# A change to a kernel

A Trainium2 kernel in Tile. Each change is traced through the code before it is run; then its result is given, and at the end why.

## The inputs

From the reference program:

~~~python
D_MODEL = 1024
BATCH = 1
SEQ = 512
DEPTH = 2
HEAD_DIM = 64
N_SLOTS = 8
DILATED_GROUPS = ((128, 1), (512, 4), (2048, 16))
N_GROUPS = len(DILATED_GROUPS)
HALF_SPAN = 64
BLK = 64
ATT_WIDTH = N_SLOTS * HEAD_DIM
QKV_WIDTH = N_GROUPS * 3 * ATT_WIDTH
ALIBI_MAX = 8.0
POOL_WINDOWS = (2, 4, 8, 16)
POOL_GROUP = 128
POOL_WIDTH = len(POOL_WINDOWS) * POOL_GROUP
IN_WIDTH = QKV_WIDTH + POOL_WIDTH + 2 * D_MODEL
D_FF = -(-8 * D_MODEL // (3 * 256)) * 256
ALPHA = (2 * DEPTH) ** 0.25
BETA = (8 * DEPTH) ** -0.25
LN_EPS = 1e-5
N_MOD = 6
kernel_name = "hybrid_dilated_attn_pool_deepnorm_adaln"
_drawn_inputs = setup_inputs
def setup_inputs(seed: int = 0) -> dict:
    key = jax.random.key(seed)
    ks = jax.random.split(key, 20)
    f32 = jnp.float32
    nrm = lambda k, shape, s: jax.random.normal(k, shape, f32) * s
    L = DEPTH
    return {
        "x": nrm(ks[0], (BATCH, SEQ, D_MODEL), 1.0),
        "c": nrm(ks[1], (BATCH, D_MODEL), 1.0),
        "w_ada": nrm(ks[2], (L, D_MODEL, N_MOD * D_MODEL), 0.2 * D_MODEL ** -0.5),
        "b_ada": nrm(ks[3], (L, N_MOD * D_MODEL), 0.01),
        "w_in": nrm(ks[4], (L, D_MODEL, IN_WIDTH), D_MODEL ** -0.5),
        "w_pool_mix": nrm(ks[5], (L, len(POOL_WINDOWS), POOL_GROUP, POOL_GROUP), POOL_GROUP ** -0.5),
        "pool_scale": 1.0 + nrm(ks[6], (L, POOL_WIDTH), 0.1),
        "w_att_out": nrm(ks[7], (L, ATT_WIDTH, D_MODEL), ATT_WIDTH ** -0.5),
        "w_pool_out": nrm(ks[8], (L, POOL_WIDTH, D_MODEL), POOL_WIDTH ** -0.5),
        "w_o": nrm(ks[9], (L, D_MODEL, D_MODEL), BETA * D_MODEL ** -0.5),
        "ln1_g": 1.0 + nrm(ks[10], (L, D_MODEL), 0.05),
        "ln1_b": nrm(ks[11], (L, D_MODEL), 0.02),
        "w_ffn_in": nrm(ks[12], (L, D_MODEL, 2 * D_FF), D_MODEL ** -0.5),
        "w_ffn_out": nrm(ks[13], (L, D_FF, D_MODEL), BETA * D_FF ** -0.5),
        "ln2_g": 1.0 + nrm(ks[14], (L, D_MODEL), 0.05),
        "ln2_b": nrm(ks[15], (L, D_MODEL), 0.02),
    }
def setup_inputs(seed=0):
    import zlib
    import numpy as np
    out = dict(_drawn_inputs(seed))
    spreads = {}
    factors = {'b_ada': 6.908}
    for name, (base, spread) in spreads.items():
        noise = np.random.default_rng([zlib.crc32(name.encode()), seed]).standard_normal(out[name].shape)
        drawn = base * np.exp(spread * noise) if base else spread * noise
        out[name] = __import__('jax').numpy.asarray(drawn.astype(out[name].dtype))
    for name, factor in factors.items():
        out[name] = (out[name] * factor).astype(out[name].dtype)
    return out
~~~

## The kernel

This version passes the check below.

~~~python
import math
from contextlib import ExitStack
import numpy as np
import concourse.bacc as bacc
import concourse.bass as bass
import concourse.tile as tile
from concourse import mybir
from concourse._compat import with_exitstack
from concourse.bass_utils import run_bass_kernel_spmd
F32 = mybir.dt.float32
F32R = mybir.dt.float32r
AF = mybir.ActivationFunctionType
ALU = mybir.AluOpType
D = 1024
S = 512
L = 2
HD = 64
NH = 8
NG = 3
RATES = (1, 4, 16)
SPAN = 64
ATT = NH * HD
WINDOWS = (2, 4, 8, 16)
DFF = 2816
P = 128
KD = D // P
KF = DFF // P
NT = S // P
ALPHA = (2 * L) ** 0.25
EPS = 1e-5
NEG = -1e30
NRES = 5
NW = 8
def slope(g, h):
    return 2.0 ** (-8.0 * (8 * g + h + 1) / 24.0)
class Net:
    def __init__(self, ctx, tc, a):
        self.tc = tc
        self.nc = tc.nc
        self.a = a
        pool = lambda name, bufs, **k: ctx.enter_context(tc.tile_pool(name=name, bufs=bufs, **k))
        self.cst = pool("cst", 1)
        self.sb = pool("sb", 1)
        self.ps = pool("ps", 1, space=bass.MemoryType.PSUM)
        self.dr = pool("dr", 1, space=bass.MemoryType.DRAM)
        self.n = 0
        self.plan = self.chunks()
        self.raws, self.ready = {}, {}
        self.pos = 0
        self.attn, self.ada, self.later = [], [], []
    def chunks(self):
        a, out = self.a, []
        res = lambda k: "w" if k < 4 else "g"
        for l in range(L):
            out += [(a["w_in"][l, k], res(k)) for k in range(KD)]
            out += [(a["w_in"][l, k], "w") for k in range(8, 12)]
            out += [(a["w_in"][l, k], "w") for k in range(36, 40)]
            out += [(a["w_in"][l, k], "w") for k in range(12, 36)]
            for m in range(8):
                if m % 2 == 0:
                    out.append((a["w_pool_out"][l, m // 2], "w"))
                out.append((a["w_in"][l, 48 + m], "w"))
            out += [(a["w_in"][l, 40 + m], "w") for m in range(8)]
            out += [(a["w_att_out"][l, m], "w") for m in range(4)]
            out += [(a["w_o"][l, k], res(k)) for k in range(KD)]
            out += [(a["w_ffn_in"][l, m], "w") for m in range(2 * KF)]
            out += [(a["w_ffn_out"][l, k], res(k - KF + NRES) if k >= KF - NRES else "w") for k in range(KF)]
        return out
    def prefetch(self, loads, splits):
        n = len(self.plan)
        for i in range(min(n, self.pos + loads)):
            if i not in self.raws and i not in self.ready:
                self.raws[i] = self.chunk(self.plan[i][0])
        for i in range(min(n, self.pos + splits)):
            if i not in self.ready:
                raw = self.raws.pop(i)
                if self.plan[i][1] == "w":
                    hi, lo = (self.t("w", [P, D], F32R, NW) for _ in range(2))
                else:
                    hi, lo = self.g([P, D], F32R), self.g([P, D], F32R)
                self.split(hi, lo, raw)
                self.ready[i] = (hi, lo)
    def weights(self, loads=4, splits=3):
        self.prefetch(max(loads, 1), max(splits, 1))
        w = self.ready[self.pos]
        self.ready[self.pos] = True
        self.pos += 1
        return w
    def defer(self, n, fn):
        self.later.append([n, fn])
    def slot(self):
        due, keep = [], []
        for e in self.later:
            e[0] -= 1
            (due if e[0] <= 0 else keep).append(e)
        self.later = keep
        for e in due:
            e[1]()
        self.attn = [g for g in self.attn if next(g, True) is None]
        while self.ada:
            if next(self.ada[0], True) is None:
                break
            self.ada.pop(0)
    def drain(self):
        while self.later or self.attn or self.ada:
            self.slot()
    def name(self, s):
        self.n += 1
        return f"{s}_{self.n}"
    def t(self, tag, shape, dt, bufs):
        return self.sb.tile(shape, dt, tag=tag, name=self.name(tag), bufs=bufs)
    def g(self, shape=(P, 2, S), dt=F32):
        return self.t("g", list(shape), dt, 25)
    def bank(self, tag="mm"):
        return self.ps.tile([P, S], F32, tag=tag, name=self.name(tag), bufs={"mm": 4, "s": 2, "pt": 2}[tag])
    def consts(self):
        nc, a = self.nc, self.a
        self.ident = self.cst.tile([P, P], F32, name="ident")
        self.ones = self.cst.tile([P, P], F32, name="ones")
        self.eps = self.cst.tile([P, 1], F32, name="eps")
        self.silc = self.cst.tile([P, KD], F32, name="silc")
        self.tab = self.cst.tile([P, 4, 256], F32, name="tab")
        self.qsc = self.cst.tile([P, 8], F32, name="qsc")
        self.edge = self.cst.tile([P, 4, 2, 8], F32, name="edge")
        self.bcol = self.cst.tile([P, L, 32], F32, name="bcol")
        self.pcol = self.cst.tile([P, L, 4], F32, name="pcol")
        self.mod = self.cst.tile([P, L, 32], F32, name="modc")
        nc.gpsimd.memset(self.ones, 1.0)
        nc.gpsimd.memset(self.eps, EPS)
        nc.scalar.dma_start(out=self.silc, in_=a["c"])
        nc.scalar.dma_start(out=self.ident, in_=a["k_ident"])
        nc.scalar.dma_start(out=self.bcol, in_=a["b_col"])
        nc.scalar.activation(self.silc, self.silc, AF.Silu)
        nc.vector.tensor_scalar(self.bcol.rearrange("p l (k e) -> p l k e", e=2)[:, :, :, 1], self.bcol.rearrange("p l (k e) -> p l k e", e=2)[:, :, :, 1], 1.0, None, op0=ALU.add)
    def more_consts(self):
        nc, a = self.nc, self.a
        nc.gpsimd.dma_start(out=self.qsc, in_=a["k_qsc"])
        nc.gpsimd.dma_start(out=self.tab, in_=a["k_tab"])
        nc.gpsimd.dma_start(out=self.edge, in_=a["k_edge"])
        nc.gpsimd.dma_start(out=self.pcol, in_=a["p_col"])
    def chunk(self, src):
        raw = self.t("raw", [P, D], F32, 4)
        self.nc.sync.dma_start(out=raw, in_=src)
        return raw
    def split(self, dst_hi, dst_lo, src):
        self.nc.scalar.copy(dst_hi, src)
        self.nc.vector.tensor_sub(dst_lo, src, dst_hi.bitcast(F32))
    def ada_acc(self, l, grp, ahead=True):
        nc = self.nc
        acc = self.t("acc", [P, 256], F32, 4)
        for c in range(2):
            raw = self.chunk(self.a["w_ada"][l, 2 * grp + c])
            if ahead:
                yield
            for kk in range(4):
                w, s = raw[:, kk * 256 : kk * 256 + 256], self.silc[:, 4 * c + kk : 4 * c + kk + 1]
                if c == 0 and kk == 0:
                    nc.vector.tensor_scalar(acc, w, s, None, op0=ALU.mult)
                else:
                    nc.vector.scalar_tensor_tensor(acc, w, s, acc, op0=ALU.mult, op1=ALU.add)
        if ahead:
            yield
        return acc
    def ada_cols(self, l, grp, ahead=True, tag="pt"):
        nc = self.nc
        acc = yield from self.ada_acc(l, grp, ahead)
        pb = self.bank(tag)
        for j in range(2):
            nc.tensor.matmul(pb[:, j : j + 1], lhsT=acc[:, j * P : j * P + P], rhs=self.ones[:, 0:1], start=True, stop=True)
        c = slice(2 * grp, 2 * grp + 2)
        self.last = nc.vector.tensor_add(self.mod[:, l, c], pb[:, 0:2], self.bcol[:, l, c])
    def mod_cols(self, l, which):
        for k in range(KD):
            yield from self.ada_cols(l, 8 * which + k)
    def mod_row(self, l, which, out):
        nc = self.nc
        row = self.g([P, D])
        out.append(row)
        nc.gpsimd.dma_start(out=row, in_=self.a["b_row"][l, which : which + 1, :].broadcast_to([P, D]))
        for q in range(4):
            acc = yield from self.ada_acc(l, 16 + 4 * which + q)
            pb = self.bank("pt")
            nc.tensor.matmul(pb[:, 0:256], lhsT=self.ones, rhs=acc, start=True, stop=True)
            r = row[:, q * 256 : q * 256 + 256]
            self.last = nc.vector.scalar_tensor_tensor(r, pb[:, 0:256], 1.0, r, op0=ALU.add, op1=ALU.add)
    def after(self, inst):
        info = mybir.DependencyInfo(mybir.DependencyClass.NoSync, mybir.DependencyReason.DATA)
        self.tc.add_manual_dep(inst.ins, self.last.ins.name, info, reason="banks")
    def mm3(self, out, whi, wlo, xhi, xlo, first, last):
        mm = self.nc.tensor.matmul
        mm(out, lhsT=whi, rhs=xhi, start=first, stop=False)
        mm(out, lhsT=whi, rhs=xlo, start=False, stop=False)
        mm(out, lhsT=wlo, rhs=xhi, start=False, stop=last)
    def proj(self, out, w, x, ks, woff=0, cols=slice(None)):
        hi, lo = w
        for i, k in enumerate(ks):
            o = woff + i * P
            xk = x(k)
            self.mm3(out[:, cols], hi[:, o : o + P], lo[:, o : o + P], xk[:, 0, cols], xk[:, 1, cols], i == 0, i == len(ks) - 1)
    def rstd(self, ss):
        nc = self.nc
        r = self.t("rs", [P, 1], F32, 4)
        ve = self.t("ve", [P, 1], F32, 4)
        tmp = self.t("nt", [P, 1], F32, 4)
        nc.scalar.activation(r, ss, AF.Sqrt, bias=self.eps, scale=1.0 / D)
        nc.vector.tensor_scalar(ve, ss, 1.0 / D, EPS, op0=ALU.mult, op1=ALU.add)
        nc.vector.reciprocal(r, r)
        nc.vector.scalar_tensor_tensor(tmp, r, ve, r, op0=ALU.mult, op1=ALU.mult)
        nc.vector.tensor_scalar(tmp, tmp, -0.5, 1.5, op0=ALU.mult, op1=ALU.add)
        nc.vector.tensor_mul(r, r, tmp)
        return r
    def stats(self, x, sm, junk):
        nc = self.nc
        nm = self.t("nm", [P, 1], F32, 4)
        ss = self.t("ss", [P, 1], F32, 4)
        nc.vector.tensor_scalar(nm, sm, -1.0 / D, None, op0=ALU.mult)
        nc.scalar.activation(junk, x, AF.Square, bias=nm, scale=1.0, accum_out=ss)
        return nm, self.rstd(ss)
    def norm0(self, x, sm):
        nc = self.nc
        hn = self.g([P, D])
        nm, r = self.stats(x, sm, hn)
        nc.vector.tensor_mul(nm, nm, r)
        nc.scalar.activation(hn, x, AF.Identity, bias=nm, scale=r)
        return hn
    def new_h(self):
        self.hA = [self.t("h", [P, 4, 2, S], F32R, 2) for _ in range(2)]
    def h(self, k):
        return self.hA[k // 4][:, k % 4]
    def h_from(self, hn, t, l, which):
        nc = self.nc
        for b in range(2):
            pb = self.bank("pt" if b else "s")
            for i in range(4):
                k = 4 * b + i
                nc.tensor.transpose(pb[:, i * P : i * P + P], hn[:, k * P : k * P + P], self.ident)
            tmp = self.t("q0", [P, 4, P], F32, 2)
            for i in range(4):
                m = 16 * which + 2 * (4 * b + i)
                sh, sc = self.mod[:, l, m : m + 1], self.mod[:, l, m + 1 : m + 2]
                src = pb[:, i * P : i * P + P]
                if b == 0:
                    nc.vector.tensor_scalar(tmp[:, i, :], src, sc, sh, op0=ALU.mult, op1=ALU.add)
                else:
                    nc.scalar.activation(tmp[:, i, :], src, AF.Identity, bias=sh, scale=sc)
            hh = self.hA[b]
            self.split(hh[:, :, 0, t * P : t * P + P], hh[:, :, 1, t * P : t * P + P], tmp)
    def first_h(self):
        nc = self.nc
        xin = self.a["x"].rearrange("(i r) d -> r i d", r=NT)
        hnT = [self.g([P, 2, S]) for _ in range(4)]
        for t in range(NT):
            x = self.g([P, D])
            nc.sync.dma_start(out=x, in_=xin[t])
            hn = self.g([P, D])
            sm = self.t("sm", [P, 1], F32, 4)
            nc.scalar.activation(hn, x, AF.Identity, accum_out=sm)
            nm, r = self.stats(x, sm, hn)
            nc.vector.tensor_scalar(hn, x, nm, r, op0=ALU.add, op1=ALU.mult)
            for b in range(2):
                pb = self.bank("pt" if b else "s")
                for i in range(4):
                    k = 4 * b + i
                    nc.tensor.transpose(pb[:, i * P : i * P + P], hn[:, k * P : k * P + P], self.ident)
                for i in range(2):
                    o = hnT[2 * b + i][:, :, t * P : t * P + P]
                    s = pb[:, i * 2 * P : (i + 1) * 2 * P].rearrange("p (a n) -> p a n", a=2)
                    if i == 0:
                        nc.vector.tensor_copy(o, s)
                    else:
                        nc.scalar.copy(o, s)
        return hnT
    def first_h_tile(self, hnT, k):
        nc = self.nc
        hh = self.h(k)
        src = hnT[k // 2][:, k % 2, :]
        nc.vector.tensor_scalar(src, src, self.mod[:, 0, 2 * k + 1 : 2 * k + 2], self.mod[:, 0, 2 * k : 2 * k + 1], op0=ALU.mult, op1=ALU.add)
        self.split(hh[:, 0, :], hh[:, 1, :], src)
    def values(self, l, hnT, pend):
        nc = self.nc
        self.vb = [self.g([P, 2, S]) for _ in range(NT)]
        w, pv = {}, {}
        def part(k, p, g):
            hh, tk, c = self.h(k), slice(p * P, p * P + P), slice(g * S, g * S + S)
            mm = nc.tensor.matmul
            mm(pv[p, g], lhsT=hh[:, 0, tk], rhs=w[k][0][:, c], start=k == 0, stop=False)
            mm(pv[p, g], lhsT=hh[:, 0, tk], rhs=w[k][1][:, c], start=False, stop=False)
            mm(pv[p, g], lhsT=hh[:, 1, tk], rhs=w[k][0][:, c], start=False, stop=k == KD - 1)
        def done(p, g):
            if (p + g) % 2:
                nc.vector.tensor_copy(self.vb[p][:, g, :], pv[p, g])
            else:
                nc.scalar.copy(self.vb[p][:, g, :], pv[p, g])
        if hnT is not None:
            first = [(p, g) for g in range(2) for p in range(NT)][:7]
            for (p, g), tag in zip(first, ["mm"] * 4 + ["s"] * 2 + ["pt"]):
                pv[p, g] = self.bank(tag)
            for k in range(KD):
                for _ in self.ada_cols(0, k, False):
                    pass
                self.first_h_tile(hnT, k)
                w[k] = self.weights(1, 1)
                for p, g in first:
                    part(k, p, g)
            for p, g in first:
                done(p, g)
            rest = [(3, 1)]
        else:
            for k in range(KD):
                w[k] = self.weights(1, 1)
            rest = [(p, g) for p in range(NT) for g in range(2)]
        for p, g in rest:
            pv[p, g] = self.bank()
            for k in range(KD):
                part(k, p, g)
            if g and pend:
                pend.pop(0)()
            done(p, g)
        self.vs = [self.g([P, 2, S]) for _ in range(3)]
        def shifted(j, vp):
            for b, tag in enumerate(("s", "pt")):
                sh = range(4) if b == 0 else range(4, 5)
                pt = self.bank(tag)
                for i, s in enumerate(sh):
                    nc.tensor.transpose(pt[:, i * P : i * P + P], vp[:, s].rearrange("d p i -> d (p i)"), self.ident)
                for i, s in enumerate(sh):
                    o = self.vs[s // 2][:, s % 2, j * P : j * P + P]
                    if i % 2:
                        nc.scalar.copy(o, pt[:, i * P : i * P + P])
                    else:
                        nc.vector.tensor_copy(o, pt[:, i * P : i * P + P])
        for j in range(4):
            self.slot()
            pb = self.bank()
            self.proj(pb, self.weights(), self.h, range(KD))
            self.defer(2, lambda j=j, vp=self.padded(pb): shifted(j, vp))
    def padded(self, pb):
        nc = self.nc
        vp = self.t("kp", [P, 5, 4, 32], F32, 2)
        src = pb.rearrange("d (p i) -> d p i", p=4)
        nc.gpsimd.memset(vp[:, 0, :, 0:16], 0.0)
        nc.gpsimd.memset(vp[:, 4, :, 16:32], 0.0)
        for p in range(4):
            mid = src[:, p, 16:112].rearrange("d (s i) -> d s i", s=3)
            if p % 2:
                nc.scalar.copy(vp[:, 1:4, p], mid)
            else:
                nc.vector.tensor_copy(vp[:, 1:4, p], mid)
        nc.scalar.copy(vp[:, 0, :, 16:32], src[:, :, 0:16])
        nc.vector.tensor_copy(vp[:, 4, :, 0:16], src[:, :, 112:128])
        return vp
    def qk(self, l, j):
        nc = self.nc
        out = {}
        qk1 = self.g([P, 2, S])
        qk2 = self.g([P, 2, S])
        dst = {"q0": self.t("q0", [P, S], F32, 2), "q1": qk1[:, 0], "k1": qk1[:, 1], "q2": qk2[:, 0], "k2": qk2[:, 1]}
        for i, nm in enumerate(("q0", "k0", "q1", "k1", "q2", "k2")):
            self.slot()
            pb = self.bank()
            self.proj(pb, self.weights(), self.h, range(KD))
            if nm == "k0":
                out[nm] = self.padded(pb)
            else:
                out[nm] = dst[nm]
                if nm[0] == "q":
                    c = j if nm == "q0" else 4 + j
                    o, i = dst[nm], pb
                    if nm == "q0":
                        o = o.rearrange("d (t p i) -> d p t i", t=4, p=4)
                        i = i.rearrange("d (p t i) -> d p t i", p=4, t=4)
                    nc.scalar.activation(o, i, AF.Copy, scale=self.qsc[:, c : c + 1])
                else:
                    nc.vector.tensor_copy(dst[nm], pb)
        return out
    def attention(self, j, x, res):
        nc = self.nc
        st = self.t("st", [P, 2, 4, 2, 2], F32, 2)
        sta = self.t("sta", [P, 4, 2, 2], F32, 2)
        pr, ptr, pvs = {}, {}, {}
        def scores(blk):
            s, tt = divmod(blk, 2)
            pr[blk] = self.g([P, 2, 2, 256])
            sc = [self.bank("s") for _ in range(2)]
            for ti in range(2):
                t = 2 * tt + ti
                for h in range(2):
                    hs = slice(64 * h, 64 * h + 64)
                    o = sc[h][:, ti * 256 : ti * 256 + 256]
                    tk = slice(t * P, t * P + P)
                    if s == 0:
                        k = x["k0"][hs, t : t + 2].rearrange("d b p i -> d (b p i)")
                        nc.tensor.matmul(o, lhsT=x["q0"][hs, tk], rhs=k, start=True, stop=True)
                    else:
                        nc.tensor.matmul(o[:, 0:P], lhsT=x["q1"][hs, tk], rhs=x["k1"][hs, tk], start=True, stop=True)
                        nc.tensor.matmul(o[:, P : 2 * P], lhsT=x["q2"][hs, tk], rhs=x["k2"][hs, tk], start=True, stop=True)
            for ti in range(2):
                t = 2 * tt + ti
                for h in range(2):
                    if s == 0:
                        tb, acc = (0 if t == 0 else 2 if t == 3 else 1), sta[:, t, h]
                    else:
                        tb, acc = 3, st[:, 1, t, h]
                    o = pr[blk][:, h, ti]
                    nc.vector.tensor_tensor_reduce(
                        out=o, in0=sc[h][:, ti * 256 : ti * 256 + 256], in1=self.tab[:, tb], op0=ALU.add, op1=ALU.min,
                        scale=-slope(s, 2 * j + h), scalar=3e38, accum_out=acc[:, 0:1],
                    )
                    nc.scalar.activation(o, o, AF.Exp, bias=acc[:, 0:1], scale=-1.0, accum_out=acc[:, 1:2])
        def transposes(blk):
            ptr[blk] = self.g([P, 2, S])
            for h in range(2):
                pt = self.bank("pt")
                for ti in range(2):
                    for b in range(2):
                        c = (2 * ti + b) * P
                        nc.tensor.transpose(pt[:, c : c + P], pr[blk][:, h, ti, b * P : b * P + P], self.ident)
                if h:
                    nc.vector.tensor_copy(ptr[blk][:, h], pt)
                else:
                    nc.scalar.copy(ptr[blk][:, h], pt)
        def values(blk):
            s, tt = divmod(blk, 2)
            if tt == 0:
                pvs[s] = self.bank()
            pv = pvs[s]
            for ti in range(2):
                t = 2 * tt + ti
                for b in range(2):
                    for h in range(2):
                        hd = (2 * j + h) * HD
                        c = (2 * ti + b) * P
                        rhs = ptr[blk][:, h, c : c + P]
                        if s == 0:
                            o = pv[64 * h : 64 * h + 64].rearrange("d (p i) -> d p i", p=4)[:, :, 32 * t : 32 * t + 32]
                            rhs = rhs.rearrange("k (p i) -> k p i", p=4)
                            v = self.vs[(t + b) // 2][:, (t + b) % 2, hd : hd + HD]
                        else:
                            o = pv[64 * h : 64 * h + 64, t * P : t * P + P]
                            v = self.vb[t][:, b, hd : hd + HD]
                        nc.tensor.matmul(o, lhsT=v, rhs=rhs, start=b == 0, stop=b == 1)
        def exchange():
            d1 = self.dr.tile([4, 4, 32, 4], F32, tag="d1", name=self.name("d1"), bufs=2)
            sv = sta.rearrange("q t h e -> q t (h e)")
            for p in range(4):
                nc.gpsimd.dma_start(out=d1[p].rearrange("t i e -> i t e"), in_=sv[32 * p : 32 * p + 32])
            nc.gpsimd.dma_start(out=st[:, 0].rearrange("q p h e -> q p (h e)"), in_=d1.rearrange("p t i e -> (t i) p e"))
        wt = self.t("wt", [P, 2, 2, 4], F32, 2)
        def weigh():
            nmn = self.t("nmn", [P, 4, 2], F32, 2)
            es = self.t("es", [P, 2, 2, 4], F32, 2)
            z = self.t("z1", [P, 2, 4], F32, 2)
            nc.vector.tensor_tensor(nmn, st[:, 0, :, :, 0], st[:, 1, :, :, 0], op=ALU.min)
            for s in range(2):
                nc.vector.tensor_sub(wt[:, s], nmn.rearrange("q p h -> q h p"), st[:, s, :, :, 0].rearrange("q p h -> q h p"))
            nc.scalar.activation(wt, wt, AF.Exp)
            for s in range(2):
                nc.vector.tensor_mul(es[:, s], wt[:, s], st[:, s, :, :, 1].rearrange("q p h -> q h p"))
            nc.vector.tensor_add(z, es[:, 0], es[:, 1])
            nc.vector.reciprocal(z, z)
            for s in range(2):
                nc.vector.tensor_mul(wt[:, s], wt[:, s], z)
        def spread():
            pt = self.bank("pt")
            nc.tensor.transpose(pt[0:16, 0:P], wt.rearrange("q s h p -> q (s h p)"), self.ident)
            wr = self.t("wr", [16, P], F32, 2)
            nc.vector.tensor_copy(wr, pt[0:16, 0:P])
            d2 = self.dr.tile([2, 2, S], F32, tag="d2", name=self.name("d2"), bufs=2)
            nc.gpsimd.dma_start(out=d2.rearrange("s h (p i) -> (s h p) i", p=4), in_=wr)
            wb = self.g([P, 2, S])
            for h in range(2):
                nc.gpsimd.dma_start(out=wb[64 * h : 64 * h + 64], in_=d2[:, h][None].broadcast_to([64, 2, S]))
            return wb
        def combine(wb):
            for s in range(2):
                nc.vector.tensor_mul(wb[:, s], pvs[s], wb[:, s])
            nc.vector.tensor_add(wb[:, 0], wb[:, 0], wb[:, 1])
            at = self.g([P, 2, S], F32R)
            self.split(at[:, 0], at[:, 1], wb[:, 0])
            res.append(at)
        for i in range(4):
            scores(i)
            if i >= 1:
                transposes(i - 1)
            if i == 2:
                exchange()
            if i >= 2:
                values(i - 2)
            yield
        transposes(3)
        values(2)
        weigh()
        yield
        values(3)
        wb = spread()
        yield
        yield
        combine(wb)
    def pooling(self, l, res):
        nc = self.nc
        mix = self.t("q0", [P, 4, P], F32, 2)
        nc.gpsimd.dma_start(out=mix, in_=self.a["w_mix"][l])
        mw = self.g([P, 2, 4, P], F32R)
        self.split(mw[:, 0], mw[:, 1], mix)
        def mixed(g, pp):
            pm = self.bank()
            self.mm3(pm, mw[:, 0, g], mw[:, 1, g], pp[:, 0], pp[:, 1], True, True)
            po = self.g([P, 2, S], F32R)
            sc = self.pcol[:, l, g : g + 1]
            nc.scalar.activation(po[:, 0], pm, AF.Copy, scale=sc)
            nc.vector.scalar_tensor_tensor(po[:, 1], pm, sc, po[:, 0].bitcast(F32), op0=ALU.mult, op1=ALU.subtract)
            res.append(po)
        for g, win in enumerate(WINDOWS):
            self.slot()
            pb = self.bank()
            self.proj(pb, self.weights(), self.h, range(KD))
            E = S + 16
            u = self.g([P, D])
            nc.gpsimd.memset(u[:, 0:8], 0.0)
            nc.gpsimd.memset(u[:, 8 + S : E], 0.0)
            nc.vector.tensor_copy(u[:, 8 : 8 + S].rearrange("c (i p) -> c p i", p=4), pb.rearrange("c (p i) -> c p i", p=4))
            cur = self.g([P, D])
            nc.vector.tensor_add(cur[:, 1:E], u[:, 0 : E - 1], u[:, 1:E])
            lo, hi, sft = 1, E, 1
            for i in range(g):
                nb = self.g([P, D])
                lo, hi = lo + sft, hi - sft
                nc.vector.tensor_add(nb[:, lo:hi], cur[:, lo - sft : hi - sft], cur[:, lo + sft : hi + sft])
                cur = nb
                sft *= 2
            for i in range(2):
                o = cur[:, 8:16] if i == 0 else cur[:, S : S + 8]
                nc.vector.tensor_mul(o, o, self.edge[:, g, i])
            v = u[:, 8 : 8 + S]
            nc.vector.scalar_tensor_tensor(v, cur[:, 8 : 8 + S], 1.0 / win, v, op0=ALU.mult, op1=ALU.subtract)
            pp = self.g([P, 2, S], F32R)
            nat = v.rearrange("c (i p) -> c p i", p=4)
            cls = lambda z: z.rearrange("c (p i) -> c p i", p=4)
            nc.scalar.copy(cls(pp[:, 0]), nat)
            nc.vector.tensor_sub(cls(pp[:, 1]), nat, cls(pp[:, 0].bitcast(F32)))
            self.defer(3, lambda g=g, pp=pp: mixed(g, pp))
    def gates(self, l, pooled):
        nc = self.nc
        ty = []
        for m in range(8):
            self.slot()
            if m % 2 == 0:
                wp = self.weights()
                tm = self.g([P, 2, S])
                ty += [tm[:, 0], tm[:, 1]]
            pg = self.bank()
            self.proj(pg, self.weights(), self.h, range(KD))
            nc.scalar.activation(ty[m], pg, AF.Sigmoid)
            py = self.bank()
            self.proj(py, wp, lambda k: pooled[k], range(4), woff=(m % 2) * S)
            nc.vector.tensor_mul(ty[m], ty[m], py)
        return ty
    def merge(self, l, att, ty):
        nc = self.nc
        sg = []
        for m in range(8):
            self.slot()
            if m % 2 == 0:
                tm = self.g([P, 2, S])
                sg += [tm[:, 0], tm[:, 1]]
            pg = self.bank()
            self.proj(pg, self.weights(), self.h, range(KD))
            nc.scalar.activation(sg[m], pg, AF.Sigmoid)
        self.drain()
        out = []
        for m in range(8):
            if m % 2 == 0:
                wa = self.weights()
            py = self.bank()
            self.proj(py, wa, lambda k: att[k], range(4), woff=(m % 2) * S)
            nc.vector.tensor_mul(sg[m], sg[m], py)
            nc.vector.tensor_add(sg[m], sg[m], ty[m])
            mg = self.g([P, 2, S], F32R)
            self.split(mg[:, 0], mg[:, 1], sg[m])
            out.append(mg)
        return out
    def tail(self, src, nres, rows, xsrc, xdst, nxt, lag):
        nc = self.nc
        K = len(src)
        tags = ("s", "s", "pt", "pt", "mm", "mm", "mm", "mm")
        acc = [[self.bank(tags[2 * t + hf]) for hf in range(2)] for t in range(NT)]
        def gemm(t, k, w, hfs=(0, 1)):
            hi, lo = w
            tk = slice(t * P, t * P + P)
            mm = nc.tensor.matmul
            for part, ws in ((0, (hi, lo)), (1, (hi,))):
                for wi, wx in enumerate(ws):
                    for hf in hfs:
                        i = mm(acc[t][hf], lhsT=src[k][:, part, tk], rhs=wx[:, hf * S : hf * S + S],
                               start=k == 0 and part == 0 and wi == 0, stop=k == K - 1 and part == 1)
                        if k == 0 and part == 0 and wi == 0:
                            self.after(i)
        for k in range(K - nres):
            w = self.weights()
            for t in range(NT):
                gemm(t, k, w)
        G, g, b = rows()
        res = {k: self.weights(1, 1) for k in range(K - nres, K)}
        pend = []
        for t in range(NT):
            x = self.g([P, D])
            nc.gpsimd.dma_start(out=x, in_=xsrc(t))
            z = self.g([P, D])
            sm = self.t("sm", [P, 1], F32, 4)
            for k in range(K - nres, K):
                gemm(t, k, res[k])
            if t >= lag and pend:
                pend.pop(0)()
            for hf in range(2):
                c = slice(hf * S, hf * S + S)
                nc.vector.tensor_mul(z[:, c], acc[t][hf], G[:, c])
            nc.vector.scalar_tensor_tensor(z, x, ALPHA, z, op0=ALU.mult, op1=ALU.add, accum_out=sm)
            hn = self.g([P, D])
            nm, r = self.stats(z, sm, hn)
            sm2 = self.t("sm", [P, 1], F32, 4)
            nc.vector.scalar_tensor_tensor(z, z, nm, g, op0=ALU.add, op1=ALU.mult)
            nc.vector.scalar_tensor_tensor(z, z, r, b, op0=ALU.mult, op1=ALU.add, accum_out=sm2)
            nc.gpsimd.dma_start(out=xdst(t), in_=z)
            if nxt is not None:
                hn = self.norm0(z, sm2)
                pend.append(lambda hn=hn, t=t: self.h_from(hn, t, *nxt))
        return pend
    def rows(self, l, i):
        nc = self.nc
        g = self.g([P, D])
        b = self.g([P, D])
        nc.gpsimd.dma_start(out=g, in_=self.a[f"ln{i}_g"][l : l + 1, :].broadcast_to([P, D]))
        nc.gpsimd.dma_start(out=b, in_=self.a[f"ln{i}_b"][l : l + 1, :].broadcast_to([P, D]))
        return g, b
    def ffn_in(self, l, pend, nbr):
        nc = self.nc
        gt = [None] * KF
        def fin(m, pa, pb):
            tmp = self.g([P, 2, S])
            nc.scalar.activation(tmp[:, 0], pa, AF.Silu)
            nc.vector.tensor_mul(tmp[:, 1], tmp[:, 0], pb)
            gt[m] = self.g([P, 2, S], F32R)
            self.split(gt[m][:, 0], gt[m][:, 1], tmp[:, 1])
        br = []
        for i in range(2 * nbr):
            w = self.weights(2, 1)
            pb = self.bank()
            br.append((w, pb))
            self.proj(pb, w, self.h, range(KD), cols=slice(0, 256))
            if i % 2 and pend:
                pend.pop(0)()
        for i in range(2 * nbr):
            self.proj(br[i][1], br[i][0], self.h, range(KD), cols=slice(256, 512))
            if i % 2:
                fin(i // 2, br[i - 1][1], br[i][1])
        for m in range(nbr, KF):
            pq = []
            for i in range(2):
                self.slot()
                pb = self.bank()
                self.proj(pb, self.weights(), self.h, range(KD))
                pq.append(pb)
            fin(m, *pq)
        return gt
    def run(self):
        a = self.a
        self.consts()
        xs = [self.dr.tile([NT, P, D], F32, name=f"xs{i}") for i in range(3)]
        xin = a["x"].rearrange("(i r) d -> r i d", r=NT)
        xout = a["out"].rearrange("(i r) d -> r i d", r=NT)
        xsrc = [lambda t: xin[t]] + [lambda t, s=s: s[t] for s in xs]
        xdst = [lambda t, s=s: s[t] for s in xs] + [lambda t: xout[t]]
        hnT = self.first_h()
        self.new_h()
        pend = []
        for l in range(L):
            self.values(l, hnT if l == 0 else None, pend)
            if l == 0:
                self.more_consts()
            self.ada.append(self.mod_cols(l, 1))
            pooled, att, G1, G2 = [], [], [], []
            self.pooling(l, pooled)
            for j in range(4):
                x = self.qk(l, j)
                self.attn.append(self.attention(j, x, att))
            self.ada.append(self.mod_row(l, 0, G1))
            ty = self.gates(l, pooled)
            merged = self.merge(l, att, ty)
            self.new_h()
            pend = self.tail(merged, KD, lambda: (G1[0], *self.rows(l, 1)), xsrc[2 * l], xdst[2 * l], (l, 1), 1)
            if l + 1 < L:
                self.ada.append(self.mod_cols(l + 1, 0))
            self.ada.append(self.mod_row(l, 1, G2))
            gt = self.ffn_in(l, pend, 2)
            self.drain()
            if l + 1 < L:
                self.new_h()
            pend = self.tail(gt, NRES, lambda: (G2[0], *self.rows(l, 2)), xsrc[2 * l + 1], xdst[2 * l + 1],
                             (l + 1, 0) if l + 1 < L else None, 2)
@with_exitstack
def encoder(ctx: ExitStack, tc: tile.TileContext, a):
    Net(ctx, tc, a).run()
def constants():
    ident = np.eye(P, dtype=np.float32)
    tab = np.zeros((4, P, 256), np.float32)
    row, col = np.arange(P)[:, None], np.arange(256)[None, :]
    qp, qi = row // 32, row % 32
    kb, kp, ki = col // 128, (col % 128) // 32, col % 32
    for v, t in enumerate((0, 1, 3)):
        qt = 128 * t + 4 * qi + qp
        kt = 128 * t - 64 + 128 * kb + 4 * ki + kp
        d = np.abs(kt - qt)
        ok = (d <= SPAN) & (kt >= 0) & (kt < S)
        tab[v] = np.where(ok, -d, NEG)
    d = np.abs(col % 128 - row)
    r21 = slope(2, 0) / slope(1, 0)
    tab[3] = np.where(col < 128, np.where(d <= SPAN, -4.0 * d, NEG), np.where(d % 4 == 0, -4.0 * r21 * d, NEG))
    qsc = np.zeros((P, 8), np.float32)
    for s in range(2):
        for j in range(4):
            for h in range(2):
                qsc[64 * h : 64 * h + 64, 4 * s + j] = HD**-0.5 / slope(s, 2 * j + h)
    edge = np.ones((4, 2, 8), np.float32)
    t = np.arange(S)
    for g, w in enumerate(WINDOWS):
        cnt = np.clip(t + w // 2, 0, S) - np.clip(t - w // 2, 0, S)
        edge[g, 0], edge[g, 1] = w / cnt[:8], w / cnt[-8:]
    c = np.ascontiguousarray
    return {
        "k_ident": ident,
        "k_tab": c(tab.transpose(1, 0, 2)),
        "k_qsc": qsc,
        "k_edge": c(np.broadcast_to(edge, (P, 4, 2, 8))),
    }
def layout(i):
    c = np.ascontiguousarray
    i = {k: np.asarray(v) for k, v in i.items()}
    w_in = i["w_in"]
    tile_m = lambda w: w.reshape(L, KD, P, -1, P).transpose(0, 3, 2, 1, 4).reshape(L, -1, P, D)
    qkv = w_in[:, :, : 9 * ATT].reshape(L, D, NG, 3, 4, P)
    v12 = qkv[:, :, 1:, 2].reshape(L, KD, P, 2 * ATT)
    v0 = tile_m(c(qkv[:, :, 0, 2]).reshape(L, D, ATT))
    qk = tile_m(c(qkv[:, :, :, :2].transpose(0, 1, 4, 2, 3, 5)).reshape(L, D, 24 * P))
    rest = tile_m(w_in[:, :, 9 * ATT :])
    out_w = lambda w: w.reshape(L, 4, P, 4, 2, P).transpose(0, 3, 2, 4, 1, 5).reshape(L, 4, P, D)
    f = i["w_ffn_in"].reshape(L, D, 2, KF, P).transpose(0, 1, 3, 2, 4).reshape(L, D, 2 * DFF)
    ada = i["w_ada"].reshape(L, 2, 4, P, 6, KD, P)
    cols = ada[:, :, :, :, [0, 1, 3, 4]].reshape(L, 2, 4, P, 2, 2, KD, P).transpose(0, 4, 6, 1, 3, 2, 5, 7)
    gate = ada[:, :, :, :, [2, 5]].reshape(L, 2, 4, P, 2, 4, 256).transpose(0, 4, 5, 1, 3, 2, 6)
    ada = np.concatenate([cols.reshape(L, 32, P, D), gate.reshape(L, 16, P, D)], axis=1)
    b_ada = i["b_ada"].reshape(L, 6, D)
    b_col = b_ada[:, [0, 1, 3, 4]].reshape(L, 2, 2, KD, P).transpose(4, 0, 1, 3, 2).reshape(P, L, 32)
    return {
        "x": c(i["x"].reshape(S, D)),
        "c": c(i["c"].reshape(KD, P).T),
        "w_ada": c(ada),
        "b_col": c(b_col),
        "b_row": c(b_ada[:, [2, 5]]),
        "w_in": c(np.concatenate([v12, v0, qk, rest], axis=1)),
        "w_mix": c(i["w_pool_mix"].transpose(0, 2, 1, 3)),
        "p_col": c(i["pool_scale"].reshape(L, 4, P).transpose(2, 0, 1)),
        "w_att_out": c(out_w(i["w_att_out"])),
        "w_pool_out": c(out_w(i["w_pool_out"])),
        "w_o": c(i["w_o"].reshape(L, KD, P, D)),
        "ln1_g": c(i["ln1_g"]),
        "ln1_b": c(i["ln1_b"]),
        "w_ffn_in": c(tile_m(f)),
        "w_ffn_out": c(i["w_ffn_out"].reshape(L, KF, P, D)),
        "ln2_g": c(i["ln2_g"]),
        "ln2_b": c(i["ln2_b"]),
        **constants(),
    }
def kernel(**inputs):
    arrays = layout(inputs)
    nc = bacc.Bacc("TRN2", target_bir_lowering=False, num_devices=1)
    a = {}
    for n, v in arrays.items():
        a[n] = nc.dram_tensor(n, v.shape, mybir.dt.from_np(v.dtype), kind="ExternalInput").ap()
    a["out"] = nc.dram_tensor("out", (S, D), F32, kind="ExternalOutput").ap()
    with tile.TileContext(nc) as tc:
        encoder(tc, a)
    r = run_bass_kernel_spmd(nc, [arrays], core_ids=[0])
    return r.results[0]["out"].reshape(1, S, D)
~~~

## The check

Each version is built for the chip and then run in the instruction-level simulator with its race detector on. The run must end, and the outputs must be finite and agree with the reference within bounds. A version can fail by a data race, a semaphore race, a deadlock, NaN or inf, wrong values, a read of memory that it has not written, or a refusal by the build. The simulator fills memory that was never written with NaN and refuses most reads of bytes that still belong to an earlier tile. Tile gives a tile its slot at its first write; tiles of one tag take their slots in the order in which the code first writes them, while other ready work may be reordered; a deadlock over slots is found when the kernel is built.

## Change 1, to the kernel above

~~~diff
--- before.py
+++ after.py
@@ -168,7 +168,7 @@
         for j in range(2):
             nc.tensor.matmul(pb[:, j : j + 1], lhsT=acc[:, j * P : j * P + P], rhs=self.ones[:, 0:1], start=True, stop=True)
         c = slice(2 * grp, 2 * grp + 2)
-        self.last = nc.vector.tensor_add(self.mod[:, l, c], pb[:, 0:2], self.bcol[:, l, c])
+        nc.vector.tensor_add(self.mod[:, l, c], pb[:, 0:2], self.bcol[:, l, c])
     def mod_cols(self, l, which):
         for k in range(KD):
             yield from self.ada_cols(l, 8 * which + k)
@@ -182,10 +182,7 @@
             pb = self.bank("pt")
             nc.tensor.matmul(pb[:, 0:256], lhsT=self.ones, rhs=acc, start=True, stop=True)
             r = row[:, q * 256 : q * 256 + 256]
-            self.last = nc.vector.scalar_tensor_tensor(r, pb[:, 0:256], 1.0, r, op0=ALU.add, op1=ALU.add)
-    def after(self, inst):
-        info = mybir.DependencyInfo(mybir.DependencyClass.NoSync, mybir.DependencyReason.DATA)
-        self.tc.add_manual_dep(inst.ins, self.last.ins.name, info, reason="banks")
+            nc.vector.scalar_tensor_tensor(r, pb[:, 0:256], 1.0, r, op0=ALU.add, op1=ALU.add)
     def mm3(self, out, whi, wlo, xhi, xlo, first, last):
         mm = self.nc.tensor.matmul
         mm(out, lhsT=whi, rhs=xhi, start=first, stop=False)
@@ -591,10 +588,8 @@
             for part, ws in ((0, (hi, lo)), (1, (hi,))):
                 for wi, wx in enumerate(ws):
                     for hf in hfs:
-                        i = mm(acc[t][hf], lhsT=src[k][:, part, tk], rhs=wx[:, hf * S : hf * S + S],
+                        mm(acc[t][hf], lhsT=src[k][:, part, tk], rhs=wx[:, hf * S : hf * S + S],
                                start=k == 0 and part == 0 and wi == 0, stop=k == K - 1 and part == 1)
-                        if k == 0 and part == 0 and wi == 0:
-                            self.after(i)
         for k in range(K - nres):
             w = self.weights()
             for t in range(NT):
@@ -699,7 +694,8 @@
                              (l + 1, 0) if l + 1 < L else None, 2)
 @with_exitstack
 def encoder(ctx: ExitStack, tc: tile.TileContext, a):
-    Net(ctx, tc, a).run()
+    with tc.manual_schedule():
+        Net(ctx, tc, a).run()
 def constants():
     ident = np.eye(P, dtype=np.float32)
     tab = np.zeros((4, P, 256), np.float32)
~~~

### Trace

1. The diff, in order.
 - `ada_cols`: the result of the `tensor_add` into `self.mod` is no longer kept in `self.last`. Operands are unchanged.
 - `mod_row`: the same for the `scalar_tensor_tensor`. The helper `after`, which added a NoSync edge, is deleted.
 - `tail.gemm`: `self.after(i)` is dropped on the k = 0, part 0, wi = 0 matmuls into the eight banks `acc`.
 - `encoder`: the whole of `Net.run()` is traced inside `tc.manual_schedule()`. This touches every tag and queue.

2. Does any name dangle? `self.last` was written in `ada_cols` and `mod_row` and read in `after` alone, and `after` was called in `gemm` alone. All of these are gone. The `mm(...)` operands, start and stop are the same. This closes: no stale name and no changed arithmetic.

3. What did the removed edges order? They put the first matmul of each `acc` bank behind the last adaLN evacuation. In traced order, `merge` calls `self.drain()` before its last eight projections, and `run` drains before the second tail. Every evacuation is therefore already written before the `acc` matmuls. If the written order is kept, the edges are redundant. If some reordering remained, slot releases would still order the bank reuse. No race comes from this removal.

4. What does the last hunk alter? The printed lines do not show the body of `manual_schedule`. Its name, together with the removal of the ordering edges, says that instructions keep the written order instead of being picked by readiness. Ready work can then no longer overtake a stalled instruction on its own engine. The question is whether any new tile is first written, in the text, ahead of the last access of the tile whose slot it needs.

5. Start, layer 0 `values`: seven banks are taken, four mm, two s and one pt. `ada_cols(0, k, False)` takes the second pt slot each trip. Its reader, the `tensor_add`, is written before the next trip's `bank("pt")`, and the held pt bank is not the one released. At k = 0, 1 and 7 the rotating tile finds the free slot. The `rest` entry (3,1) takes an mm bank after the `done` calls. This closes.

6. Middle, `attention`: `scores` takes both s banks and reads both before the next call. `transposes` takes one pt per h and copies it at once. `pvs[0]` and `pvs[1]` hold mm banks until `combine`. Projections take the other mm slots, and their evacuations follow directly. Deferred `mixed` and `shifted` write and read inside one call. No inversion is seen here.

7. First tail, called with `nres = KD = 8` and `lag = 1`. The tags are `("s", "s", "pt", "pt", "mm", "mm", "mm", "mm")`, and `acc[t][hf]` uses `tags[2 * t + hf]`:
 - acc[0] = s, s
 - acc[1] = pt, pt
 - acc[2] and acc[3] = the four mm banks
 
 The bank limits are s 2, pt 2, mm 4, so all eight PSUM banks are taken.

8. Trip t = 0: `gemm(0, k, res[k])` runs for k = 0..7. `pend` is empty. Two `tensor_mul` read acc[0][0] and acc[0][1], which frees both s slots. The trip ends with `pend.append(lambda ... self.h_from(hn, t, *nxt))`.

9. Trip t = 1: `gemm(1, k, res[k])` fills acc[1], which is both pt slots. Then `if t >= lag and pend: pend.pop(0)()` is true (1 >= 1), so `h_from(hn, 0, l, 1)` is written here. Only after it comes `nc.vector.tensor_mul(z[:, c], acc[t][hf], G[:, c])` with t = 1, the sole reader of acc[1].

10. Inside that `h_from`:
 - b = 0 takes `bank("s")`, free since step 8. Four transposes, four DVE `tensor_scalar` and a split follow, and all can run.
 - b = 1 takes `bank("pt")`. Both pt slots belong to acc[1][0] and acc[1][1], neither of which has been read. The first transpose is the tile's first write, so it must wait for the release of acc[1][0].

11. Is there a way round the wait? The release needs the DVE `tensor_mul` of acc[1][0]. On the vector queue that multiply stands behind the `tensor_sub` of the b = 1 split. That subtraction needs `tmp`, written by four `nc.scalar.activation` that read `pb`, which the blocked transposes write. The cycle is: PE transpose, ACT activation and copy, DVE `tensor_sub`, DVE `tensor_mul` of acc[1], release of pt, PE transpose. The Trainium skill states that the VectorE queue is strict FIFO, so the multiply cannot pass the subtraction in hardware. In the unchanged version the scheduler may place the ready multiply first, since it does not depend on `h_from`. That freedom is what kept the cycle from closing there.

12. Does the second tail repeat it? With `lag = 2` the first pop is at t = 2. acc[1] was multiplied at t = 1, so pt is free. That tail closes, and the inversion is particular to `lag = 1`.

13. The raw tag, 4 slots, in `ffn_in`: the last `weights(2, 1)` leaves one loaded raw, chunk X. `slot()` then starts an ada generator, which takes a raw and yields. `weights()` now loads X+1, X+2 and X+3 ahead of the split of X. That makes five live raws in text order against four slots. The DMA sits on SP and the split on ACT and DVE, so the hardware queues would not form a ring by themselves. An allocator walking the text in order would still find no slot. This comes later than step 9 and is of the same kind.

14. Weighing. The removed edges and names are harmless. The order fixed by the new context makes the pt request at t = 1 of the layer 0 attention tail wait on a reader that stands behind it. That is a cycle over slots on every run, with no dependence on timing or values, and it would surface when slots are assigned at build. The one reservation is that the body of `manual_schedule` is not printed. The forecast is a deadlock over the pt banks, first met in the first `tail`.

Verdict before the run: it deadlocks (chance of passing: 6 in 100).

### Result

The version deadlocked.

~~~text
DeadlockException: Deadlock detected!
Tile raw_752_4289 (needed by I-4290, InstDMACopy from kernel.py::143) is waiting for a slot of tag 'raw' of pool 'sb' (bufs=4); all of that tag's slots are held by raw_735_4170, raw_736_4172, raw_740_4203, raw_748_4258.
Tile pt_680_3895 (needed by I-3896, InstMatmult from kernel.py::233) is waiting for a slot of tag 'pt' of pool 'ps' (bufs=2); all of that tag's slots are held by pt_634_3698, pt_635_3699.
If the tiles on a line above must be live at the same time, raise bufs= for their tag or give some of them another tag.
  line 776, in kernel: with tile.TileContext(nc) as tc:
~~~

## Trying a fix

Steps 9 to 11 found it: pt_680, wanted by I-3896, is their b = 1 bank, and pt_634 and pt_635 are acc[1]. The raw_752 wait likely follows from the stalled splits. A repair must put acc[t]'s reads before the pop, whatever `lag` is; `h_from` stays whole.

~~~diff
--- before.py
+++ after.py
@@ -605,9 +605,9 @@
             for k in range(K - nres, K):
                 gemm(t, k, res[k])
-            if t >= lag and pend:
-                pend.pop(0)()
             for hf in range(2):
                 c = slice(hf * S, hf * S + S)
                 nc.vector.tensor_mul(z[:, c], acc[t][hf], G[:, c])
+            if t >= lag and pend:
+                pend.pop(0)()
             nc.vector.scalar_tensor_tensor(z, x, ALPHA, z, op0=ALU.mult, op1=ALU.add, accum_out=sm)
             hn = self.g([P, D])
~~~

Both multiplies of acc[1] now precede `h_from`, so its pt transpose waits only on earlier work. No g tile is first written between the old and new place, so that count is unchanged. The splits then free raws. Step 13's five raws remain, but the split of X needs nothing from the waiting load if engines advance separately, as I-4290 beside I-3896 suggests. The risk is another inversion, hidden so far, in `ffn_in` or layer 1. Chance of passing: 86 in 100.

The patched version passed the check.

The run confirms the repair and the forecast: `ffn_in` and layer 1 hid no second inversion. The try's sentence on g tiles is false: `z` is a g tile, and the first multiply, which lies between the old and the new place of the pop, is its first write. `z` is now first written before `h_from` reads the earlier trip's `hn`, so both can be live at once; the tag's 25 slots were enough, as the passing build shows. It was not run on a chip. The patch cures the fault for the check and keeps the whole change; it gives up only the chance for `h_from`'s work to precede the multiplies of `acc[t]`. The cause's "must put acc[t]'s reads before the pop" is too strong: by step 12's argument, `lag` 2 in the first call would likely do, untested.

## Why change 1 failed

The deciding rule comes from the stated Tile behaviour and the message: a tile takes its slot at its first write, and with each engine's order kept and all of the tag's slots held, their last readers may not all stand behind work that needs the new tile. The first kernel had no `tc.manual_schedule()` (its body is not printed), so the ready `tensor_mul` could be placed first.

On a chip. The build stops while the instructions are being ordered, so no program exists and nothing reaches a chip.

The trace in hindsight. The forecast of the trace was right. Steps 7 to 11 decided it, and the message's `pt` line bears them out.

Step 13 is false where it calls the raw count "of the same kind". Its five live raws are recounted correctly (X, one ada raw, X+1, X+2, X+3), but the split of X does not need the load of X+3. The patched version keeps those lines and builds, so no ring stands there.

Step 4 rested on a guess about the unprinted `manual_schedule`; the results support it. The pass also shows that dropping `after` breaks nothing in the checked run with the written order kept; without that order it was not tested.

To carry over. When a change fixes instructions to their written order, check the work written between a tile's first write and its last reader, callbacks included. If that work first writes a tile of the same tag while all of the tag's slots are held, and the last reader of each of them must wait, on its own engine or through others, for something that needs the new tile, the slots form a ring.
